# A change to a kernel

A Trainium2 kernel in raw Bass. Each change is traced through the code before it is run; then its result is given, and at the end why.

## The inputs

From the reference program:

~~~python
D_MODEL = 1024
BATCH = 1
SEQ = 256
DEPTH = 1
MEM_LEN = 256
EPS = 1e-6
LRU_WIDTH = 512
LRU_BLOCKS = 8
LRU_BLOCK = LRU_WIDTH // LRU_BLOCKS
CONV_WIDTH = 4
LRU_C = 8.0
MLA_HEADS = 8
QK_NOPE = 64
QK_ROPE = 32
QK_HEAD = QK_NOPE + QK_ROPE
V_DIM = 64
Q_LORA = 256
KV_LORA = 128
MLA_WIDTH = MLA_HEADS * V_DIM
ROPE_THETA = 10000.0
Q_BLOCK = 128
MIX_WIDTH = LRU_WIDTH + MLA_WIDTH
OFF_Y = LRU_WIDTH
OFF_CQ = 2 * LRU_WIDTH
OFF_CKV = OFF_CQ + Q_LORA
OFF_KR = OFF_CKV + KV_LORA
IN_COLS = OFF_KR + QK_ROPE
MEM_HEADS = 4
MEM_HEAD_DIM = 128
MEM_WIDTH = MEM_HEADS * MEM_HEAD_DIM
D_FF = 2816
FFN_CONV = 3
DEPTH_2 = 2
HEAD_DIM = 64
N_ATTN_HEADS = D_MODEL // HEAD_DIM
N_DIFF_HEADS = N_ATTN_HEADS // 4
DIL_GROUPS = ((128, 1), (512, 4), (2048, 16))
HEADS_PER_DIL = (N_ATTN_HEADS - N_DIFF_HEADS) // len(DIL_GROUPS)
N_DIL_HEADS = HEADS_PER_DIL * len(DIL_GROUPS)
DIL_WIDTH = N_DIL_HEADS * HEAD_DIM
DIFF_QK_DIM = HEAD_DIM // 2
DIFF_V_WIDTH = N_DIFF_HEADS * HEAD_DIM
def setup_inputs(seed=0):
    out = dict(first_inputs(seed))
    for name, value in second_inputs(seed + 1).items():
        if name != "x":
            out[name + "_2"] = value
    return out
def setup_inputs(seed=0):
    import zlib
    import numpy as np
    out = dict(_drawn_inputs(seed))
    spreads = {}
    factors = {'lru_b_a': 8.0,
     'lru_b_i': 8.0,
     'mem_attn_norm': 6.776,
     'mem_norm': 3.802,
     'mem_q_norm': 3.429,
     'mem_k_norm': 3.421,
     'ffn_conv_b': 3.707,
     'attn_norm_2': 2.848,
     'dil_q_gain_2': 8.0,
     'dil_k_gain_2': 8.0,
     'diff_q_gain_2': 8.0,
     'diff_k_gain_2': 5.434,
     'diff_lambda_q2_2': 6.539,
     'diff_lambda_k2_2': 2.824,
     'diff_out_gain_2': 24.886,
     'hgrn_norm_2': 33.785,
     'hgrn_out_gain_2': 109.476,
     'ffn_norm_2': 8.0,
     'moe_norm_2': 7.232}
    for name, (base, spread) in spreads.items():
        noise = np.random.default_rng([zlib.crc32(name.encode()), seed]).standard_normal(out[name].shape)
        drawn = base * np.exp(spread * noise) if base else spread * noise
        out[name] = __import__('jax').numpy.asarray(drawn.astype(out[name].dtype))
    for name, factor in factors.items():
        out[name] = (out[name] * factor).astype(out[name].dtype)
    return out
~~~

## The kernel

This version passes the check below. Parts that the changes do not touch are left out, as marked.

~~~python
import math
import numpy as np
import concourse.bass as bass
from concourse import mybir
F32 = mybir.dt.float32
I32 = mybir.dt.int32
U32 = mybir.dt.uint32
ALU = mybir.AluOpType
ACT = mybir.ActivationFunctionType
AX = mybir.AxisListType.X
P = 128
S = 256
WORK = 13312
TT = S // P
D = 1024
KD = D // P
EPS = 1e-6
# ... lines 18 to 24 stand in the diff
Q_LORA, KV_LORA, ROPE = 256, 128, 32
HEADS, NOPE, QK, VD = 8, 64, 96, 64
TAIL = Q_LORA + KV_LORA + ROPE
D_FF = 2816
# ... lines 29 to 33 left out
NE, FE = 8, 3584
ECH = FE // HALF
E_UNITS = 6 * ECH
# ... lines 37 to 39 left out
    at, out = 0, {}
# ... lines 41 to 44 left out
CONST, N_CONST = offsets([("ident", P), ("ones", P), ("inv_freq", ROPE // 2), ("reset", S),
# ... lines 46 to 61 left out
UNITS_AT, N_FIXED = offsets([("w_in_x", 2), ("w_in_tail", 2), ("w_in_y", 2), ("w_mem_kv", 4), ("w_uq", 1), ("w_ukv", 1), ("w_out", 4),
# ... lines 63 to 65 left out
N_UNITS = N_FIXED + NE * E_UNITS
FIRST_RAW = N_FIXED % RAW
assert E_UNITS % RAW == 0 and E_UNITS % SPLIT == 0
EXPERT_ORDER = []
for _c in range(ECH + 1):
    if _c < ECH:
        EXPERT_ORDER += [("gate", _c, 0), ("gate", _c, 1), ("up", _c, 0), ("up", _c, 1)]
    if _c > 0:
        EXPERT_ORDER += [("down", _c - 1, 0), ("down", _c - 1, 1)]
UNIT_OF = {u: j for j, u in enumerate(EXPERT_ORDER)}
NARROW_ORDER = []
for _c in range(ECH + 1):
    if _c < ECH:
        NARROW_ORDER += [("gate", _c, 0), ("up", _c, 0), ("gate", _c, 1), ("up", _c, 1)]
    if _c > 0:
        NARROW_ORDER += [("down", _c - 1, 0), ("down", _c - 1, 1)]
# ... lines 82 to 95 stand in the diff
M = 64
TURN = (0, 1, 2, 6, 3, 7, 4, 5)
OVER = 2 * NE
DIL_SLOPES = [2.0 ** (-8.0 * (h + 1) / 16) for h in range(16)]
NORMS = ["attn_norm", "mem_norm", "mem_attn_norm", "ffn_norm", "attn_norm_2", "ffn_norm_2", "hgrn_norm_2", "moe_norm_2"]
def build(nc, units_d, consts_d, cols_d, rows_d, lru_w_d, x_d, mem_d, pos_d, out_d):
    def sb(name, shape, dt=F32):
# ... lines 103 to 115 stand in the diff
    rows = sb("rows", [N_ROWS])
    pos = sb("pos", [TT], I32)
# ... lines 118 to 124 stand in the diff
    consts_r = nc.alloc_sbuf_tensor_at("consts_r", [P, N_CONST], F32R, offset=consts_at)
    ps = nc.alloc_psum_tensor("ps", [P, 8, HALF], F32)
    taken = [0]
    def tiny(n):
        taken[0] += n
        assert taken[0] <= 416
        return small[:, taken[0] - n:taken[0]]
    def area(at, *shape, of=None):
        n = int(np.prod(shape))
        assert at + n <= WORK
        v = (work if of is None else of)[:, at:at + n]
        if len(shape) == 2:
            v = v.rearrange("p (a b) -> p a b", a=shape[0])
# ... lines 138 to 143 stand in the diff
        return cols[:, COLS[name] + c:COLS[name] + c + n]
    def row(name, n):
        return rows[:, ROWS[name]:ROWS[name] + n]
# ... lines 147 to 149 left out
    SHARED = {
        "oT_hi": dict(mla=4, mem=2, attn=4, hgrn=4), "hid_hi": dict(ffn=FT, ffn2=FT), "hid": dict(ffn=FT, ffn2=FT, narrow=0),
# ... lines 152 to 154 left out
        "oT_ps": dict(mla=2, mem=2, attn=4, hgrn=4, narrow=0), "oT": dict(mla=4, mem=2, attn=4, hgrn=4),
# ... lines 156 to 158 left out
        "gu": dict(ffn=FT, ffn2=FT, narrow=0), "in_copied": dict(lru=8, mem=6), "in_read": dict(attn=12, hgrn=14),
        "first": dict(ffn=FT, ffn2=FT, narrow=0), "summed": dict(ffn=FT, ffn2=FT), "gated": dict(lru=1, hgrn=2), "product": dict(lru=2, ffn=FT, ffn2=FT),
        "in": dict(lru=8, mem=8, attn=16, hgrn=24), "gated_sigmoid": dict(ffn=FT, ffn2=FT, narrow=0), "gated_read": dict(ffn=FT, ffn2=FT),
# ... lines 162 to 168 left out
    def sem(name):
        shared = place.get(name, (name, 0))[0]
        if shared not in sems:
            sems[shared] = nc.alloc_semaphore(shared)
        return sems[shared]
    def reached(name, value):
        return sem(name), value + place.get(name, (name, 0))[1]
    def tile_of(name, i):
        return reached(name, 3 * (i // TT) + 2 + i % TT)
    raw_loaded = [sem(f"raw_loaded{i}") for i in range(RAW)] + [sem(name) for name in ("lru_w_loaded", "mem_loaded",)]
# ... lines 179 to 198 left out
    dist_at = CONST["dist"]
# ... lines 200 to 205 left out
    xn_flat = xn[:].rearrange("p t d -> p (t d)")
# ... lines 207 to 237 left out
    parts = [area(2048 * i, TT, D, of=work_r) for i in range(2)]
    before_b, ones_b = [work_b[:, 25600 + P * i:25600 + P * (i + 1)] for i in range(2)]
    sel_b = work_b[:, 25856:25856 + TT * NE].rearrange("p (t e) -> p t e", t=TT)
# ... lines 241 to 247 stand in the diff
    Gw = junk[:, 0:256].rearrange("p (t s) -> p t s", t=TT)
    slot, slot1, slot64 = const("slot", P), const("slot1", P), const("slot64", P)
    ey, yl = area(4608, HALF), area(5120, HALF)
# ... lines 251 to 313 left out
    dec = tiny(32)
    attn_ms, attn_std = junk[:, 128:208], junk[:, 208:288]
    rh, rl = sb("rh", [KD * NE], F32R), sb("rl", [KD * NE], F32R)
# ... lines 317 to 333 stand in the diff
    narrow_row_and_gate = junk[:, 478:482]
    over = sb("over", [1], I32)
    xsel = rcmp[1][:, 0:TT * NE].rearrange("p (t e) -> p t e", t=TT)
# ... lines 337 to 339 left out
    def narrow_after(g, c):
        return E_UNITS * g + (4 if c == 0 else 6 * c + 2)
    def group_of(g):
# ... lines 343 to 362 stand in the diff
    @block.tensor
    def _(pe):
        newest = [0]
        def unit(n):
            pe.wait_ge(sem("hi_made"), n + 1)
            newest[0] = n
            return wh[:, n % SPLIT, :], wl[:, n % SPLIT, :]
        def rest_made():
            pe.wait_ge(sem("lo_made"), newest[0] + 1)
# ... lines 372 to 1148 left out
        def group(g):
            wide, h, first_s, narrow_s = group_of(g)
            def wide_unit(what):
                j = UNIT_OF[what]
                pe.wait_ge(sem("hi_made"), N_FIXED + E_UNITS * h + j + 1)
                s = (N_FIXED + j) % SPLIT
                return by_k((wh[:, s, :], wl[:, s, :]), 4 if what[0] != "down" else 2, HALF if what[0] != "down" else D)
            def wide_rest(what):
                return lambda: pe.wait_ge(sem("lo_made"), N_FIXED + E_UNITS * h + UNIT_OF[what] + 1)
# ... lines 1158 to 1276 left out
        def expert(p, i):
# ... lines 1278 to 1283 left out
            def rest_of(what):
                return lambda: pe.wait_ge(sem("lo_made"), of(E_UNITS, N_FIXED + UNIT_OF[what] + 1))
            def unit_of(what):
                j = UNIT_OF[what]
                pe.wait_ge(sem("hi_made"), of(E_UNITS, N_FIXED + j + 1))
# ... lines 1289 to 1291 left out
            def down(d, half):
# ... lines 1293 to 1354 left out
        with nc.tensor.If(nc.tensor.value_load(over[0:1, 0:1], min_val=0, max_val=1)):
# ... lines 1356 to 1362 left out
    def _(sp_):
        sp_.dma_start(cols[:], cols_d).then_inc(sem("cols_loaded"), 16)
        for t in range(TT):
            sp_.dma_start(x[:, t, :], x_d[:, t, :]).then_inc(sem(f"x{t}_loaded"), 16)
        early = CONST["reset"]
# ... lines 1368 to 1374 stand in the diff
                sp_.wait_ge(sem("lo_made"), n - RAW + 1)
            load(n, n, units_d[n])
            if n == 2:
                sp_.dma_start(consts[:, early:CONST["dist"]], consts_d[:, early:CONST["dist"]]).then_inc(sem("consts_loaded"), 16)
            if n == 3:
                sp_.dma_start(lru_w[:], lru_w_d).then_inc(sem("lru_w_loaded"), 16)
            if n == RAW - 1:
# ... lines 1382 to 1392 stand in the diff
                sp_.wait_ge(*reached("narrow_gu", g * E_UNITS + NARROW_OF[what] + 1))
# ... lines 1394 to 1428 stand in the diff
        made = [0]
        def hi_to(m):
            for n in range(made[0], m):
# ... lines 1432 to 1438 stand in the diff
            src = mem if name == "mem_norm" else x
            if 0 in tiles:
                if name == "attn_norm":
                    pass
                elif name == "mem_norm":
                    act.wait_ge(*reached("mem_loaded", 16))
                elif name not in SCALED_LATER:
# ... lines 1446 to 1481 left out
        def scales(n):
            act.wait_ge(*reached("scale_ps", n))
            A(scale_row, ps[:, 4, 0:S], ACT.Copy).then_inc(sem("scale_row"), 1)
# ... lines 1485 to 1487 left out
        def attention(stage, between={}):
            heads, a = ATT_HEADS[stage], att[stage]
            n = len(heads)
            for i in range(n + 1):
                if i < n:
# ... lines 1493 to 1495 left out
                    for t in range(TT):
                        A(a["p"][i % 3][:, t * S:(t + 1) * S], ps[:, i % 2, t * S:(t + 1) * S], ACT.Exp,
                          bias=a["nmax"][:, 2 * i + t:2 * i + t + 1], scale=(a["scale"][:, t, i:i + 1] if a["scale"] is not None else 1.0),
                          accum_out=a["sum"][:, 2 * i + t:2 * i + t + 1]).then_inc(sem(stage + "_att_probs"), 1)
                j = i - 1
                if j >= 0:
# ... lines 1502 to 1506 left out
                    A(a["pT"][j % 2], ps[:, 2, :], ACT.Copy).then_inc(sem(stage + "_att_probsT"), 1)
                if i in between:
                    between[i]()
        def oT_high(stage, groups, gain=1.0):
# ... lines 1511 to 1518 left out
        def lru_in_copied(j):
            act.wait_ge(*reached("lru_in", j + 1))
            dst, b = (xrp[:, j, 3:3 + S], 4 + j) if j < LC else (yg[:, j - LC, :], j - LC + 2)
            A(dst, ps[:, b, 0:S], ACT.Copy).then_inc(sem("lru_in_copied"), 1)
        def mem_copied(j):
            act.wait_ge(*tile_of("mem_in", j))
            A((ek, ev, eq)[j // 2][:, j % 2, :], ps[:, 4 + j % 4, :], ACT.Copy).then_inc(sem("mem_in_copied"), 1)
# ... lines 1526 to 1535 left out
        for t in range(TT):
            act.wait_ge(*tile_of("tail", t))
            A(tail[:, t, :], ps[:, t, 0:TAIL], ACT.Copy).then_inc(sem("tail_copied"), 1)
# ... lines 1539 to 1561 left out
        A(z, z, ACT.Sigmoid, scale=2.0 * math.sqrt(2.0 / math.pi) * 0.044715).then_inc(sem("gelu_sig"), 1)
# ... lines 1563 to 1588 left out
        for t in range(TT):
            for h in range(2):
                act.wait_ge(*reached("mla_q", 2 * t + h + 1))
                A(mq[:, t * HEADS + 4 * h:t * HEADS + 4 * h + 4, :],
                  ps[:, 2 * t + h, 0:384].rearrange("p (a b) -> p a b", a=4), ACT.Copy).then_inc(sem("mla_q_copied"), 1)
# ... lines 1594 to 1599 left out
        for t in range(TT):
            for h in range(2):
# ... lines 1602 to 1604 left out
                A(mv[:, t, h * 256:(h + 1) * 256].rearrange("p (a b) -> p a b", a=4), kv[:, :, NOPE:NOPE + VD],
                  ACT.Copy).then_inc(sem("mla_kv_copied"), 1)
# ... lines 1607 to 1622 left out
        A(hTh[:, 0:LC, :], th[0][:], ACT.Copy).then_inc(sem("lru_hi"), 1)
# ... lines 1624 to 1645 left out
        def mem_query(u):
            act.wait_ge(*reached("mem_in", 7 + u))
            A(eq[:, :, S * u:S * (u + 1)], ps[:, 4 + u, :].rearrange("p (t c) -> p t c", t=TT),
              ACT.Copy).then_inc(sem("mem_in_copied"), 1)
# ... lines 1650 to 1653 left out
        def mem_exponentials(i):
# ... lines 1655 to 1658 left out
            for t in range(TT):
                A(a["p"][i % 3][:, t * S:(t + 1) * S], ps[:, i % 2, t * S:(t + 1) * S], ACT.Exp,
                  bias=a["nmax"][:, 2 * i + t:2 * i + t + 1], scale=mem_scale(i)[:, t:t + 1],
                  accum_out=a["sum"][:, 2 * i + t:2 * i + t + 1]).then_inc(sem("mem_att_probs"), 1)
        def mem_probsT(i):
# ... lines 1664 to 1666 left out
            A(att["mem"]["pT"][i % 2], ps[:, 2, :], ACT.Copy).then_inc(sem("mem_att_probsT"), 1)
        def mem_oT_high(g):
            act.wait_ge(*reached("mem_oT_ps", g + 1))
            A(hTh[:, 2 * g:2 * g + 2, :], ps[:, MEM_OT[g], :].rearrange("p (a b) -> p a b", a=2),
              ACT.Copy).then_inc(sem("mem_oT_hi"), 1)
# ... lines 1672 to 1694 left out
        for f in range(FT + 2):
            if f < FT:
                act.wait_ge(*reached("ffn_gu", f + 1))
                b = 2 * (f % 2)
                A(gu[f % 2], ps[:, b:b + 2, 0:S], ACT.Copy).then_inc(sem("ffn_first"), 1)
# ... lines 1700 to 1712 left out
            if f >= 2:
                j = f - 2
                act.wait_ge(*reached("ffn_product", j + 1))
                A(hidh[:, j, :], sg[j % 4], ACT.Copy).then_inc(sem("ffn_hid_hi"), 1)
        hi_to(UNITS_AT["attn_w_in"] + 2)
        norm("attn_norm_2", UNITS_AT["attn_w_in"] + 3)
        at = UNITS_AT["attn_w_in"]
# ... lines 1720 to 1746 left out
        def turned(j):
# ... lines 1748 to 1750 left out
            A(apT[j % 2][:], ps[:, PT_BANK, 0:DIST_W], ACT.Copy).then_inc(sem("dil_att_probsT"), 1)
        def attn_oT_high(n):
            act.wait_ge(*reached("attn_oT_ps", n + 1))
            A(oTh[n], ps[:, QT_BANK, :].rearrange("p (a b) -> p a b", a=2), ACT.Copy).then_inc(sem("attn_oT_hi"), 1)
# ... lines 1755 to 1842 left out
        for f in range(FT + 2):
            if f < FT:
                b = 2 * (f % 2)
                act.wait_ge(*reached("ffn2_gu", f + 1))
                A(gu2[f % 4], ps[:, b:b + 2, 0:S], ACT.Copy).then_inc(sem("ffn2_first"), 1)
# ... lines 1848 to 1851 left out
            if 1 <= f <= FT:
                j = f - 1
                act.wait_ge(*reached("ffn2_product", j + 1))
                A(hidh[:, j, :], sg[j % 4], ACT.Copy).then_inc(sem("ffn2_hid_hi"), 1)
        hi_to(UNITS_AT["hgrn_w_in"] + 2)
        A(rh[:], col("moe_w_router_2", 0, KD * NE), ACT.Copy).then_inc(sem("router_hi"), 1)
# ... lines 1858 to 1861 left out
        at = UNITS_AT["hgrn_w_in"]
# ... lines 1863 to 1871 left out
        def values(half, t):
            act.wait_ge(*reached("hgrn_in", (9, 21)[half] + t))
            A(gv[half][:, t, :], ps[:, t, :], ACT.Copy).then_inc(sem("hgrn_in_read"), 1)
# ... lines 1875 to 1897 left out
        def keys_turned(half, b):
# ... lines 1899 to 1901 left out
            A(kstT[:, 2 * b:2 * b + 2, :], ps[:, 5 - b, :].rearrange("p (a c) -> p a c", a=2),
              ACT.Copy).then_inc(sem("hgrn_keysT_copied"), 1)
# ... lines 1904 to 1914 left out
        def out_turned(half, b):
            act.wait_ge(*reached("hgrn_oT_ps", 2 * half + b + 1))
# ... lines 1917 to 1984 left out
        for h in range(2):
            cs = slice(h * HALF, (h + 1) * HALF)
            for t in range(TT):
                A(parts[0][:, t, cs], x[:, t, cs], ACT.Copy, scale=token_scale[:, t:t + 1]).then_inc(sem("tokens_part"), 1)
# ... lines 1989 to 1995 left out
        def group(g):
            wide, h, first_s, narrow_s = group_of(g)
            wide_next = g + 1 < NG and GROUPS[g + 1][0] is not None
            def hi(j, g=g):
                n = STREAM_AT[g, 0, EXPERT_ORDER[j]]
                act.wait_ge(*raw_of(n))
                act.wait_ge(sem("unit_used"), E_UNITS * group_of(g)[1] + j + 1)
                A(wh[:, (N_FIXED + j) % SPLIT, :], raw_at(n), ACT.Copy).then_inc(sem("hi_made"), 1)
            def wide_silu(c):
                act.wait_ge(sem("unit_used"), E_UNITS * h + UNIT_OF["gate", c, 1] + 1 + SPLIT)
                act.wait_ge(sem("hidden"), ECH * h + c + 2)
                A(esg, ps[:, 0, :], ACT.Silu).then_inc(sem("gate_silu"), 1)
            def hidden_high(c):
                act.wait_ge(sem("hidden_transposed"), ECH * h + c + 1)
                A(ehh[c % 2][:], ps[:, 2, :].rearrange("p (a b) -> p a b", a=4), ACT.Copy).then_inc(sem("hidden_hi"), 1)
            def narrow_read(c):
# ... lines 2012 to 2014 left out
                A(ey, ps[:, 3, :], ACT.Copy).then_inc(sem("narrow_first"), 1)
# ... lines 2016 to 2019 left out
            for c in range(ECH):
# ... lines 2021 to 2034 left out
                if c == 3:
# ... lines 2036 to 2038 left out
                    A(both_rows_and_gates[:, o], ps[:, 2, o], ACT.Copy).then_inc(sem("bank7_free"), 2)
                if wide:
                    hidden_high(c)
                if wide and c == ECH - 1:
                    act.wait_ge(sem("unit_used"), E_UNITS * (h + 1) + SPLIT)
# ... lines 2044 to 2060 left out
            act.wait_ge(*reached("narrow_gu", E_UNITS * (g + 1)))
            A(yl, ps[:, 7, :], ACT.Copy, scale=narrow_row_and_gate[:, 3:4]).then_inc(sem("y_scaled"), 2)
        def over_experts():
            with nc.scalar.Fori(0, NE) as p:
                for i in range(2):
                    expert(p, i)
        def expert(p, i):
# ... lines 2068 to 2070 left out
                return p * (2 * m) + (NE * m + i * m + n)
            def bank7(k):
                return p * 6 + (6 * NG + k)
            def hi(j):
# ... lines 2075 to 2081 stand in the diff
            for q, (what, c, half) in enumerate(EXPERT_ORDER):
                if what == "up" and half == 1:
                    act.wait_ge(sem("unit_used"), of(E_UNITS, q + 1 + SPLIT))
                    act.wait_ge(sem("hidden"), of(ECH, c + 2))
                    A(esg, ps[:, 2 * (c % 2), :], ACT.Silu).then_inc(sem("gate_silu"), 1)
                if what == "down" and c == ECH - 2 and half == 0:
                    act.wait_ge(sem("bank7_full"), bank7(5 + i))
                    act.wait_ge(sem("out_written"), every(16, 16 * TT))
                    A(slot_row_and_gate, ps[:, 7, 0:4], ACT.Copy).then_inc(sem("bank7_free"), 1)
                if q == E_UNITS - 1:
                    act.wait_ge(sem("bank7_free"), bank7(5 + i))
                    act.wait_ge(sem("unit_used"), of(E_UNITS, E_UNITS + SPLIT))
                    for h in range(2):
                        A(y[:, h * HALF:(h + 1) * HALF], ps[:, 4 + h, :], ACT.Copy,
                          scale=slot_row_and_gate[:, 3:4]).then_inc(sem("y_scaled"), 1)
                if what == "down" and c == ECH - 2 and half == 0:
                    hidden_high(ECH - 1)
                if what == "down" and c == ECH - 1 and half == 0 and i == 1:
                    for r in range(4):
                        tokens_high(r, bank7(7 + r), width=S)
                hi(q + SPLIT)
                if what == "gate" and half == 1 and c > 0:
# ... lines 2104 to 2109 left out
        with nc.scalar.If(nc.scalar.value_load(over[0:1, 0:1], min_val=0, max_val=1)):
            for r in range(4):
                tokens_high(r, NG * 6 + 1 + r, width=S)
# ... lines 2113 to 2119 stand in the diff
        G_ = nc.gpsimd
        G_.memset(junk[:], 1.0).then_inc(sem("idle_columns"), 1)
        pool.wait_ge(*reached("mla_kv", 4))
        pool.dma_start(consts[:, CONST["dist"]:], consts_d[:, CONST["dist"]:]).then_inc(sem("dist_loaded"), 16)
        pool.wait_ge(*reached("hgrn_oT_ps", 4))
        pool.wait_ge(sem("consts_loaded"), 16)
        G_.tensor_copy(before_b, const("before", P)).then_inc(sem("masks"), 1)
# ... lines 2127 to 2151 left out
        for g, (wide, narrow) in enumerate(GROUPS):
# ... lines 2153 to 2157 left out
        with nc.gpsimd.If(nc.gpsimd.value_load(over[0:1, 0:1], min_val=0, max_val=1)):
            for e in range(NE, NE + OVER):
                add_rows(e, TT + e, 6 * NG + (e - NE) // 2 * 6 + 5 + e % 2)
            pool.wait_ge(sem("out_written"), 16 * (TT + NE + OVER))
    @block.vector
    def _(dve):
        V = nc.vector
# ... lines 2165 to 2169 left out
        def settle():
            step(V.tensor_copy(lam4[:, 7:8], ones[:, 0:1]))
        made = [0]
# ... lines 2173 to 2179 stand in the diff
            for g in range(groups):
                dve.wait_ge(*reached(stage + "_oT_hi", g + 1))
                V.scalar_tensor_tensor(out=hTl[:, 2 * g:2 * g + 2, :], in0=ps[:, g, :].rearrange("p (a b) -> p a b", a=2),
                                       scalar=gain, in1=hTh[:, 2 * g:2 * g + 2, :].bitcast(F32), op0=ALU.mult,
                                       op1=ALU.subtract).then_inc(sem(stage + "_oT"), 1)
        def tile_mean(name, t):
            i = NORM_OF[name]
            dve.wait_ge(*reached("norm_ssq", 2 * i + t + 1))
            V.tensor_scalar(msum[:, 2 * i + t:2 * i + t + 1], ssq[:, 2 * i + t:2 * i + t + 1], 1.0 / D, EPS, ALU.mult,
                            ALU.add).then_inc(sem("norm_ms"), 1)
        def tile_rows(name, t):
# ... lines 2191 to 2193 left out
            V.tensor_scalar(xn[:, t, :], x[:, t, :], rstd[:, 2 * i + t:2 * i + t + 1], None, ALU.mult).then_inc(sem("norm_xn"), 1)
# ... lines 2195 to 2301 left out
        step(V.scalar_tensor_tensor(out=sp["p"], in0=sp["p"], scalar=1.0, in1=sp["s"], op0=ALU.add, op1=ALU.mult))
        step(V.tensor_scalar(sp["c"], sp["c"], 0.0, -8.0, ALU.max, ALU.mult))
        V.scalar_tensor_tensor(out=sp["out"], in0=sp["p"], scalar=-16.0, in1=sp["c"], op0=ALU.mult,
                               op1=ALU.add).then_inc(sem("softplus"), 1)
# ... lines 2306 to 2365 left out
        V.scalar_tensor_tensor(out=z, in0=z, scalar=1.0 / 0.044715, in1=yg[:], op0=ALU.add,
                               op1=ALU.mult).then_inc(sem("gelu_z"), 1)
# ... lines 2368 to 2578 left out
        at = UNITS_AT["attn_w_in"]
# ... lines 2580 to 2600 left out
        def biased(i):
            _, _, _, dist, slope, n = score_of(i)
# ... lines 2603 to 2789 left out
        at = UNITS_AT["hgrn_w_in"]
# ... lines 2791 to 2982 left out
        V.scalar_tensor_tensor(out=tmp, in0=before_in, scalar=1.0, in1=sel, op0=ALU.add, op1=ALU.mult)
        step(V.scalar_tensor_tensor(out=load_of, in0=total, scalar=1.0, in1=const("others", NE), op0=ALU.add, op1=ALU.mult))
# ... lines 2985 to 3002 left out
        step(V.tensor_tensor(sums, by_turn, const("unit0", NE).unsqueeze(1).to_broadcast(one_each), ALU.mult))
        step(V.tensor_reduce(in_turn_of, sums, AX, ALU.add))
        V.tensor_copy(order[:], in_turn_of).then_inc(sem("ordered"), 1)
# ... lines 3006 to 3071 left out
        def weigh(e, by, weights=Gw, rows_by=row_and_gate):
            for t in range(TT):
                V.tensor_scalar(weights[:, t, :], by, places[:, bass.ds(e, 1), t], None, ALU.is_equal)
            V.tensor_copy(rows_by[:, :, 3], gates[:, bass.ds(e, 1), :]).then_inc(sem("weighted"), 1)
        def group(g):
            wide, h, first_s, narrow_s = group_of(g)
            wide_next = g + 1 < NG and GROUPS[g + 1][0] is not None
            def lo(j, g=g):
                s = (N_FIXED + j) % SPLIT
                dve.wait_ge(sem("hi_made"), N_FIXED + E_UNITS * group_of(g)[1] + j + 1)
                V.tensor_tensor(wl[:, s, :], raw_at(STREAM_AT[g, 0, EXPERT_ORDER[j]]), wh[:, s, :].bitcast(F32),
                                ALU.subtract).then_inc(sem("lo_made"), 1)
            def wide_hidden(c):
                dve.wait_ge(sem("gate_silu"), ECH * h + c + 1)
                dve.wait_ge(sem("unit_used"), E_UNITS * h + UNIT_OF["up", c, 1] + 1 + SPLIT)
                V.tensor_tensor(eh[c % 2], esg, ps[:, 1, :], ALU.mult).then_inc(sem("hidden"), 1)
# ... lines 3088 to 3133 left out
            for j in range(SPLIT - 1) if wide_next else ():
                lo(j, g + 1)
            narrow_hidden(ECH - 1)
            if wide_next:
                lo(SPLIT - 1, g + 1)
            for q in (2, 3):
                next_tokens(q)
        def over_experts():
            with nc.vector.Fori(0, NE) as p:
                for i in range(2):
                    expert(p, i)
        def expert(p, i):
            def of(m, n):
                return p * (2 * m) + (NH * m + i * m + n)
            def bank7(k):
                return p * 6 + (6 * NG + k)
# ... lines 3150 to 3156 stand in the diff
                V.tensor_tensor(ehl[c % 2][:], ps[:, 6, :].rearrange("p (a b) -> p a b", a=4),
                                ehh[c % 2][:].bitcast(F32), ALU.subtract).then_inc(sem("expert_hid"), 1)
            lo(SPLIT - 1)
            for q, (what, c, half) in enumerate(EXPERT_ORDER):
                if what == "up" and half == 1:
# ... lines 3162 to 3164 left out
                    V.tensor_tensor(eh[c % 2], esg, ps[:, 2 * (c % 2) + 1, :], ALU.mult).then_inc(sem("hidden"), 1)
                if what == "down" and c == ECH - 2 and half == 0:
                    hidden_low(ECH - 1)
                if (what, c, half) in (("up", ECH - 1, 1), ("down", ECH - 2, 0)):
                    lo(q - 1 + SPLIT)
                if q < E_UNITS - 2 and (what, c) != ("up", ECH - 1):
                    lo(q + SPLIT)
                if what == "gate" and half == 1 and c > 0:
                    hidden_low(c - 1)
                if q == 12:
                    dve.wait_ge(sem("bank7_full"), bank7(4 + i))
                    weigh(p * 2 + (NE + i), slot)
# ... lines 3177 to 3181 left out
            lo(E_UNITS - 2 + SPLIT)
        for g in range(NG):
            group(g)
        with nc.vector.If(nc.vector.value_load(over[0:1, 0:1], min_val=0, max_val=1)):
            dve.wait_ge(sem("bank7_full"), NG * 6)
            over_tables()
            choose(NE)
            for r in range(4):
                tokens_low(r, NH * 4 + 1 + r, wide=True)
# ... lines 3191 to 3197 stand in the diff
def constants():
    c = np.zeros((P, N_CONST), np.float32)
    def put(name, v):
        v = np.asarray(v, np.float32).reshape(P, -1)
        c[:, CONST[name]:CONST[name] + v.shape[1]] = v
    p = np.arange(P)
    put("ident", np.eye(P))
    put("ones", np.ones((P, P)))
    put("inv_freq", np.broadcast_to(10000.0 ** (-np.arange(0, ROPE, 2) / ROPE), (P, ROPE // 2)))
    put("reset", np.broadcast_to(np.arange(S) % CHUNK != 0, (P, S)))
    put("chunk_causal", (p[:, None] % CHUNK) <= (p[None, :] % CHUNK))
    put("slot", np.broadcast_to(p, (P, P)))
    put("before", p[:, None] < p[None, :])
    put("slot1", np.broadcast_to(p + 1, (P, P)))
# ... lines 3212 to 3218 stand in the diff
    put("out_row", np.concatenate([row, 2 * row, 2 * row + 1], axis=2))
    put("tie", np.broadcast_to((np.arange(NE)[None, :] < np.arange(NE)[:, None]).reshape(1, -1), (P, NE * NE)))
    dist = []
    for window, dilation in ((128, 1), (512, 4), (2048, 16), (S, 1)):
        for t in range(TT):
            gap = (t * P + p)[:, None] - np.arange(P * (t + 1))[None, :]
            dist.append(np.where((gap >= 0) & (gap % dilation == 0) & (gap <= window), gap, FAR))
    put("dist", np.concatenate(dist, axis=1))
    return c
def by_feature(v, n):
    return np.moveaxis(np.asarray(v, np.float32).reshape(-1, n, P), 2, 0).reshape(P, -1)
def k_tiles(w):
    k, n = w.shape
    return w.reshape(k // P, P, n).transpose(1, 0, 2).reshape(P, -1)
def lay_out(a):
    f = {k: np.asarray(v) for k, v in a.items()}
    cols = np.zeros((P, N_COLS), np.float32)
    for name in COLS:
        v = f[name]
        n = {"ffn_conv_w": 2 * FT, "ffn_conv_b": 2 * FT}.get(name, max(1, v.shape[-1] // P))
        if name in ("dil_q_gain_2", "dil_k_gain_2", "diff_q_gain_2", "diff_k_gain_2"):
            m = np.tile(v.reshape(-1), P // v.size)[:, None]
        elif name in ("mla_q_norm", "mla_k_norm"):
            m = np.pad(v.reshape(-1), (0, P - v.size))[:, None]
        elif name == "moe_w_router_2":
            m = k_tiles(v[0])
        else:
            m = by_feature(v, n)
        cols[:, COLS[name]:COLS[name] + m.shape[1]] = m
    rows = np.zeros((1, N_ROWS), np.float32)
    for name in ROWS:
        rows[0, ROWS[name]:ROWS[name] + f[name].size] = f[name].reshape(-1)
# ... lines 3251 to 3256 stand in the diff
    def by_halves(at, w, width=HALF):
        for j in range(w.shape[1] // width):
            for half in range(2):
                put(at + 2 * j + half, k_tiles(w[half * HALF:(half + 1) * HALF, j * width:(j + 1) * width]))
    def by_rows(at, w):
        for j in range(w.shape[0] // S):
            put(at + j, k_tiles(w[j * S:(j + 1) * S]))
# ... lines 3264 to 3268 left out
    put(U["w_uq"], k_tiles(f["w_uq"][0]))
    put(U["w_ukv"], k_tiles(f["w_ukv"][0]))
# ... lines 3271 to 3275 left out
    for name, gate, up in (("w_up", w_up[:, :D_FF], w_up[:, D_FF:]),
                           ("ffn_gate_up", f["ffn_w_gate_2"][0], f["ffn_w_up_2"][0])):
# ... lines 3278 to 3282 left out
    for j in range(4):
# ... lines 3284 to 3287 left out
        put(U["attn_w_in"] + 3 * j + 2, np.concatenate([w_attn[k, :, v0:v0 + 256] for k in range(KD)], axis=1))
    by_rows(U["attn_w_out"], np.roll(f["attn_w_out_2"][0], S, axis=0))
    by_rows(U["ffn_w_down"], f["ffn_w_down_2"][0])
    w_hg = f["hgrn_w_in_2"][0]
    for half in range(2):
        cut = slice(half * HALF, (half + 1) * HALF)
        wq, wf, wv, wg = [w_hg[:, D * i:D * (i + 1)][:, cut] for i in range(4)]
# ... lines 3295 to 3300 left out
    for e in range(NE):
        for j, (what, c, half) in enumerate(EXPERT_ORDER):
            w = f[f"moe_w_{what}_2"][0, e]
            if what == "down":
# ... lines 3305 to 3311 stand in the diff
        for d in range(2):
            for c in range(LC):
                for b in range(2):
                    gates[64 * b:64 * b + 64, d, i, c, 64 * b:64 * b + 64] = w[d, 2 * c + b]
    def token_major(v):
        return np.ascontiguousarray(v.reshape(TT, P, -1).transpose(1, 0, 2))
    return {"units": units, "consts": constants(), "cols": cols, "rows": rows,
            "lru_w": gates.reshape(P, 16, P), "x": token_major(f["x"]),
            "mem": token_major(f["mem"]),
            "pos": np.ascontiguousarray(f["positions"].reshape(TT, P).T.astype(np.int32))}
def kernel(**inputs):
# ... lines 3323 to 3326 left out
    args = [nc.dram_tensor("in_" + name, a.shape, mybir.dt.from_np(a.dtype), kind="ExternalInput").ap()
# ... lines 3328 to 3333 left out
~~~

## The check

Each version is built for the chip and then run in the instruction-level simulator with its race detector on. The run must end, and the outputs must be finite and agree with the reference within bounds. A version can fail by a data race, a semaphore race, a deadlock, NaN or inf, wrong values, a read of memory that it has not written, or a refusal by the build. The simulator fills memory that was never written with NaN and refuses most reads of bytes that still belong to an earlier tile.

## Change 1, to the kernel above

~~~diff
--- before.py
+++ after.py
@@ -18,7 +18,7 @@
 HALF = 512
 UNIT = 2048
 RAW = 7
-RING = RAW + 2
+RING = RAW + 3
 SPLIT = 3
 LRU_W = 512
 LC = LRU_W // P
@@ -82,14 +82,21 @@
 NARROW_OF = {u: j for j, u in enumerate(NARROW_ORDER)}
 GROUPS = ((0, 1), (None, 2), (3, 4), (5, 6), (None, 7))
 NG, NH = len(GROUPS), sum(_w is not None for _w, _ in GROUPS)
-STREAM = [(0, 0, _u) for _u in EXPERT_ORDER[:SPLIT]]
+NARROW_IN_PAIRS = []
+for _c in range(ECH + 1):
+    if _c < ECH:
+        NARROW_IN_PAIRS += [("gate", _c, 0), ("gate", _c, 1), ("up", _c, 0), ("up", _c, 1)]
+    if _c > 0:
+        NARROW_IN_PAIRS += [("down", _c - 1, 0), ("down", _c - 1, 1)]
+AHEAD = 4
+STREAM = [(0, 0, _u) for _u in EXPERT_ORDER[:AHEAD]]
 for _g, (_w, _) in enumerate(GROUPS):
     for _c in range(ECH):
-        _at = 6 * _c + (1 if _c == 0 else -2) + (2 if _c == 0 else 3)
+        _at = AHEAD if _c == 0 else 2 + 6 * _c
         _wide = EXPERT_ORDER[_at:_at + (4 if _c == 0 else 6)] if _w is not None else []
-        STREAM += [(_g, 0, _u) for _u in _wide] + [(_g, 1, _u) for _u in NARROW_ORDER if _u[1] == _c - (_u[0] == "down")]
+        STREAM += [(_g, 0, _u) for _u in _wide] + [(_g, 1, _u) for _u in NARROW_IN_PAIRS if _u[1] == _c - (_u[0] == "down")]
     if _g + 1 < NG and GROUPS[_g + 1][0] is not None:
-        STREAM += [(_g + 1, 0, _u) for _u in EXPERT_ORDER[:SPLIT]]
+        STREAM += [(_g + 1, 0, _u) for _u in EXPERT_ORDER[:AHEAD]]
     STREAM += [(_g, 1, ("down", ECH - 1, _h)) for _h in range(2)]
 STREAM_AT = {_u: N_FIXED + _n for _n, _u in enumerate(STREAM)}
 assert len(STREAM) == len(STREAM_AT) == NE * E_UNITS
@@ -103,13 +110,12 @@
         return nc.alloc_sbuf_tensor(name, [P] + shape, dt)
     wh = sb("wh", [SPLIT, UNIT], F32R)
     wl = sb("wl", [SPLIT, UNIT], F32R)
-    x = sb("x", [TT, D])
     hT_at = nc.sbuf_base
     hT_both = sb("hT_both", [2, KD, S], F32R)
     hTh, hTl = hT_both[:, 0, :, :], hT_both[:, 1, :, :]
-    xn = sb("xn", [TT, D])
     work_at = nc.sbuf_base
     work = sb("work", [WORK])
+    x = sb("x", [TT, D])
     consts_at = nc.sbuf_base
     consts = sb("consts", [N_CONST])
     cols = sb("cols", [N_COLS])
@@ -118,7 +124,11 @@
     junk = sb("junk", [HALF])
     small = sb("small", [416])
     sb("pad", [(-nc.sbuf_base % 128) // 4])
+    raw_base = nc.sbuf_base
     raw = sb("raw", [RAW, UNIT])
+    xn = sb("xn", [TT, D])
+    raw_and_xn = nc.alloc_sbuf_tensor_at("raw_and_xn", [P, RAW + 1, UNIT], F32, offset=raw_base)
+    work_and_x = nc.alloc_sbuf_tensor_at("work_and_x", [P, 2, UNIT], F32, offset=work_at + 4 * (WORK - UNIT))
     hTh_f, hTl_f = [nc.alloc_sbuf_tensor_at(f"hT_f{i}", [P, KD, S], F32, offset=hT_at + 4 * KD * S * i) for i in range(2)]
     work_r = nc.alloc_sbuf_tensor_at("work_r", [P, WORK], F32R, offset=work_at)
     work_b = nc.alloc_sbuf_tensor_at("work_b", [P, 2 * WORK], mybir.dt.bfloat16, offset=work_at)
@@ -138,6 +148,9 @@
         if len(shape) == 3:
             v = v.rearrange("p (a b c) -> p a b c", a=shape[0], b=shape[1])
         return v
+    def routing_area(at, *shape):
+        v = consts[:, CONST["dist"] + at:CONST["dist"] + at + int(np.prod(shape))]
+        return v if len(shape) == 1 else v.rearrange("p (a b) -> p a b", a=shape[0])
     def const(name, n, at=0):
         return consts[:, CONST[name] + at:CONST[name] + at + n]
     def col(name, c, n=1):
@@ -241,7 +254,7 @@
     ehh = [area(8192 + 512 * b, 4, P, of=work_r) for b in range(2)]
     ehl = [area(9216 + 512 * b, 4, P, of=work_r) for b in range(2)]
     eh = [area(10240 + 512 * b, HALF) for b in range(2)]
-    esg = area(11264, HALF)
+    esg = consts[:, dist_at:dist_at + HALF]
     y = area(6144, D)
     TOKEN_BANKS, LATER_BANKS = (7, 2, 3, 1), (0, 1, 6, 2)
     G = area(4096, TT, 2 * P, of=work_r)
@@ -317,17 +330,17 @@
     alpha = sb("alpha", [2, 24])
     rt = junk[:, 328:408].rearrange("p (i t e) -> p i t e", i=5, t=TT)
     logitsT = work[0:NE, 12992:12992 + S]
-    rcmp = [area(12288 + 128 * i, TT * NE * NE) for i in range(2)]
-    slots = area(11776, NE + OVER + 2, TT)
-    places = area(11828, NE + OVER, TT)
-    gates = area(11876, NE + OVER, TT)
-    by_turn = area(11924, NE, NE)
-    place_of, gate_of = area(11988, TT, NE), area(12004, TT, NE)
-    load_of, turn_of, in_turn_of = area(12020, NE), area(12028, NE), area(12036, NE)
+    rcmp = [routing_area(HALF + 128 * i, TT * NE * NE) for i in range(2)]
+    slots = routing_area(768, NE + OVER + 2, TT)
+    places = routing_area(820, NE + OVER, TT)
+    gates = routing_area(868, NE + OVER, TT)
+    by_turn = routing_area(916, NE, NE)
+    place_of, gate_of = routing_area(980, TT, NE), routing_area(996, TT, NE)
+    load_of, turn_of, in_turn_of = routing_area(1012, NE), routing_area(1020, NE), routing_area(1028, NE)
     order = sb("order", [NE], I32)
     counted_slots = junk[:, 442:466].rearrange("p (i e) -> p i e", i=TT + 1)
     row_and_gate = junk[:, 466:474].rearrange("p (t c) -> p t c", t=TT)
-    narrow_weights, narrow_rows = area(7680, TT, P), area(12044, TT, 4)
+    narrow_weights, narrow_rows = area(7680, TT, P), routing_area(1036, TT, 4)
     both_rows_and_gates = junk[:, 474:482]
     slot_row_and_gate = junk[:, 474:478]
     out_row = sb("out_row", [3], U32)
@@ -343,20 +356,29 @@
         wide, narrow = GROUPS[g]
         before = sum(w is not None for w, _ in GROUPS[:g])
         return wide is not None, before, narrow - (wide is not None), narrow
+    def raw_slot(n):
+        return raw[:, (n - N_FIXED) % RAW, :]
     def slot_of(n):
         m = (n - N_FIXED) % RING
         return n % RAW if n < N_FIXED else (N_FIXED + m) % RAW if m < RAW else m
     def fixed_loads(slot):
         return len(range(slot, N_FIXED, RAW)) if slot < RAW else 1
+    FIRST_PAIR = N_FIXED + RAW + 1
+    def signal_of(n):
+        return slot_of(n if n < FIRST_PAIR else n - (n - N_FIXED) % 2)
     def raw_of(n):
-        return raw_loaded[slot_of(n)], 16 * (fixed_loads(slot_of(n)) + (n - N_FIXED) // RING + 1)
+        return raw_loaded[signal_of(n)], 16 * (fixed_loads(signal_of(n)) + (n - N_FIXED) // RING + 1)
     def raw_again(j):
         slot = (N_FIXED + j) % RAW
-        before = sum(slot_of(n) == slot for n in range(N_FIXED, N_UNITS))
+        before = len([n for n in range(N_FIXED, N_UNITS)
+                      if signal_of(n) == slot and (n < FIRST_PAIR or (n - N_FIXED) % 2 == 0)])
         return raw_loaded[slot], 16 * (fixed_loads(slot) + before + j // RAW + 1)
-    spare = [xn_flat, x[:].rearrange("p t d -> p (t d)")]
     def raw_at(n):
-        return raw[:, slot_of(n), :] if slot_of(n) < RAW else spare[slot_of(n) - RAW]
+        m = (n - N_FIXED) % RING
+        return raw_and_xn[:, m, :] if m <= RAW else work_and_x[:, m - RAW - 1, :]
+    def raw_pair(n):
+        m = (n - N_FIXED) % RING
+        return (raw_and_xn[:, m:m + 2, :] if m < RAW else work_and_x[:]).rearrange("p a n -> p (a n)")
     def counted(ins, name, by=1):
         counts[name] = counts.get(name, 0) + by
         ins.then_inc(sem(name), by)
@@ -1368,7 +1390,7 @@
         sp_.dma_start(consts[:, 0:early], consts_d[:, 0:early]).then_inc(sem("params"), 16)
         sp_.dma_start(pos[:], pos_d).then_inc(sem("params"), 16)
         def load(n, slot_n, source):
-            sp_.dma_start(raw[:, slot_n % RAW, :], source).then_inc(raw_loaded[slot_n % RAW], 16)
+            sp_.dma_start(raw_slot(slot_n), source).then_inc(raw_loaded[slot_n % RAW], 16)
         head = RAW + FIRST_RAW
         for n in range(head):
             if n >= RAW:
@@ -1382,11 +1404,17 @@
                 sp_.wait_ge(*reached("norm_transposed", 4))
                 sp_.dma_start(mem[:], mem_d).then_inc(sem("mem_loaded"), 16)
                 sp_.dma_start(rows[:], rows_d.partition_broadcast(P)).then_inc(sem("rows_loaded"), 16)
-        assert (N_FIXED + RAW - head) % RAW == 0 and all(u[:2] == (0, 0) for u in STREAM[:RAW])
-        with nc.sync.Fori(0, (N_FIXED + RAW - head) // RAW) as g:
+        pairs_d = units_d.rearrange("(a b) p n -> a (b p n)", b=2).rearrange("a (p m) -> a p m", p=P)
+        def of_pair(pair, half):
+            return pairs_d[pair][:, half * UNIT:(half + 1) * UNIT]
+        assert (N_FIXED - head) % RAW == 0 and STREAM[:RAW + 1] == [(0, 0, u) for u in EXPERT_ORDER[:RAW + 1]]
+        with nc.sync.Fori(0, (N_FIXED - head) // RAW) as g:
             for j in range(RAW):
                 sp_.wait_ge(sem("lo_made"), g * RAW + (head + j - RAW + 1))
                 load(None, head + j, units_d[g * RAW + (head + j)])
+        for n in range(N_FIXED, N_FIXED + RAW):
+            sp_.wait_ge(sem("lo_made"), n - RAW + 1)
+            load(None, n, of_pair(n // 2, n % 2))
         def freed(n):
             g, narrow, what = STREAM[n - N_FIXED]
             if narrow:
@@ -1394,35 +1422,44 @@
             else:
                 sp_.wait_ge(sem("lo_made"), N_FIXED + group_of(g)[1] * E_UNITS + UNIT_OF[what] + 1)
         sp_.wait_ge(sem("ordered"), 1)
-        at = [nc.sync.value_load(order[0:1, s:s + 1], min_val=N_FIXED, max_val=N_FIXED + (NE - 1) * E_UNITS) for s in range(NE)]
-        for n in range(N_FIXED + RAW, N_UNITS):
+        at = [nc.sync.value_load(order[0:1, s:s + 1], min_val=N_FIXED // 2, max_val=(N_FIXED + (NE - 1) * E_UNITS) // 2) for s in range(NE)]
+        sp_.wait_ge(*reached("hgrn_oT_ps", 4))
+        n = N_FIXED + RAW
+        sp_.dma_start(raw_at(n), of_pair(at[0] + RAW // 2, RAW % 2)).then_inc(raw_loaded[signal_of(n)], 16)
+        for n in range(FIRST_PAIR, N_UNITS, 2):
             g, narrow, what = STREAM[n - N_FIXED]
+            assert what[2] == 0 and STREAM[n + 1 - N_FIXED] == (g, narrow, (what[0], what[1], 1))
             if n - RING >= N_FIXED:
-                freed(n - RING)
-            elif n == N_FIXED + RAW:
-                sp_.wait_ge(*reached("hgrn_oT_ps", 4))
+                for overwritten in (n - RING, n - RING + 1):
+                    freed(overwritten)
             else:
                 sp_.wait_ge(sem("out_written"), 16 * TT)
                 sp_.wait_ge(sem("tokens_left"), 2)
-            sp_.dma_start(raw_at(n), units_d[at[GROUPS[g][narrow]] + UNIT_OF[what]]).then_inc(raw_loaded[slot_of(n)], 16)
+            sp_.dma_start(raw_pair(n), pairs_d[at[GROUPS[g][narrow]] + UNIT_OF[what] // 2]).then_inc(raw_loaded[signal_of(n)], 16)
         def again(n, before, source):
             sp_.wait_ge(sem("lo_made"), before)
-            load(None, n, units_d[source])
+            load(None, n, source)
         sp_.wait_ge(sem("routed"), 1)
         with nc.sync.If(nc.sync.value_load(over[0:1, 0:1], min_val=0, max_val=1)):
             sp_.wait_ge(*reached("narrow_gu", NG * E_UNITS))
             made_before = N_FIXED + NH * E_UNITS
-            groups = NE * E_UNITS // RAW
-            for j in range(RAW):
-                load(None, N_UNITS + j, units_d[N_FIXED + j])
+            twice = 2 * RAW
+            groups = NE * E_UNITS // twice
+            for j in range(twice):
+                if j < RAW:
+                    load(None, N_UNITS + j, of_pair((N_FIXED + j) // 2, j % 2))
+                else:
+                    again(N_UNITS + j, made_before + j - RAW + 1, of_pair((N_FIXED + j) // 2, j % 2))
             with nc.sync.Fori(1, groups) as g:
-                for j in range(RAW):
-                    again(N_UNITS + j, g * RAW + (made_before + j - RAW + 1), g * RAW + (N_FIXED + j))
+                for j in range(twice):
+                    again(N_UNITS + j, g * twice + (made_before + j - RAW + 1),
+                          of_pair(g * RAW + (N_FIXED + j) // 2, j % 2))
             with nc.sync.Fori(0, groups) as g:
-                for j in range(RAW):
-                    again(N_UNITS + j, g * RAW + (made_before + NE * E_UNITS + j - RAW + 1), g * RAW + (N_FIXED + j))
+                for j in range(twice):
+                    again(N_UNITS + j, g * twice + (made_before + NE * E_UNITS + j - RAW + 1),
+                          of_pair(g * RAW + (N_FIXED + j) // 2, j % 2))
             for j in range(SPLIT):
-                again(N_UNITS + j, made_before + OVER * E_UNITS + j - RAW + 1, N_FIXED + j)
+                again(N_UNITS + j, made_before + OVER * E_UNITS + j - RAW + 1, of_pair((N_FIXED + j) // 2, j % 2))
     @block.scalar
     def _(act):
         A = nc.scalar.activation
@@ -1432,7 +1469,7 @@
                 act.wait_ge(raw_loaded[n % RAW], 16 * (n // RAW + 1))
                 if n >= SPLIT:
                     act.wait_ge(*released[n - SPLIT])
-                A(wh[:, n % SPLIT, :], raw[:, n % RAW, :], ACT.Copy).then_inc(sem("hi_made"), 1)
+                A(wh[:, n % SPLIT, :], raw_slot(n), ACT.Copy).then_inc(sem("hi_made"), 1)
             made[0] = max(made[0], m)
         def norm_stats(name, tiles=range(TT), last=True):
             i = NORM_OF[name]
@@ -2075,7 +2112,7 @@
                 n = N_FIXED + j
                 act.wait_ge(raw_again(j)[0], p * (32 * E_UNITS // RAW) + raw_again(i * E_UNITS + j)[1])
                 act.wait_ge(sem("unit_used"), of(E_UNITS, j + 1))
-                A(wh[:, n % SPLIT, :], raw[:, n % RAW, :], ACT.Copy).then_inc(sem("hi_made"), 1)
+                A(wh[:, n % SPLIT, :], raw_slot(n), ACT.Copy).then_inc(sem("hi_made"), 1)
             def hidden_high(c):
                 act.wait_ge(sem("hidden_transposed"), of(ECH, c + 1))
                 A(ehh[c % 2][:], ps[:, 6, :].rearrange("p (a b) -> p a b", a=4), ACT.Copy).then_inc(sem("hidden_hi"), 1)
@@ -2113,7 +2150,7 @@
             for n in range(N_UNITS, N_UNITS + SPLIT):
                 act.wait_ge(*raw_again(n - N_UNITS))
                 act.wait_ge(sem("unit_used"), NH * E_UNITS + n - N_UNITS + 1)
-                A(wh[:, n % SPLIT, :], raw[:, n % RAW, :], ACT.Copy).then_inc(sem("hi_made"), 1)
+                A(wh[:, n % SPLIT, :], raw_slot(n), ACT.Copy).then_inc(sem("hi_made"), 1)
             over_experts()
     @block.gpsimd
     def _(pool):
@@ -2173,7 +2210,7 @@
         def lo_to(m):
             for n in range(made[0], m):
                 dve.wait_ge(sem("hi_made"), n + 1)
-                V.tensor_tensor(wl[:, n % SPLIT, :], raw[:, n % RAW, :], wh[:, n % SPLIT, :].bitcast(F32),
+                V.tensor_tensor(wl[:, n % SPLIT, :], raw_slot(n), wh[:, n % SPLIT, :].bitcast(F32),
                                 ALU.subtract).then_inc(sem("lo_made"), 1)
             made[0] = max(made[0], m)
         def oT_low(stage, groups, gain=1.0):
@@ -3150,7 +3187,7 @@
             def lo(j):
                 n = N_FIXED + j
                 dve.wait_ge(sem("hi_made"), of(E_UNITS, n + 1))
-                V.tensor_tensor(wl[:, n % SPLIT, :], raw[:, n % RAW, :], wh[:, n % SPLIT, :].bitcast(F32),
+                V.tensor_tensor(wl[:, n % SPLIT, :], raw_slot(n), wh[:, n % SPLIT, :].bitcast(F32),
                                 ALU.subtract).then_inc(sem("lo_made"), 1)
             def hidden_low(c):
                 dve.wait_ge(sem("hidden_hi"), of(ECH, c + 1))
@@ -3191,7 +3228,7 @@
             for j in range(SPLIT - 1):
                 n = N_UNITS + j
                 dve.wait_ge(sem("hi_made"), N_FIXED + NH * E_UNITS + j + 1)
-                V.tensor_tensor(wl[:, n % SPLIT, :], raw[:, n % RAW, :], wh[:, n % SPLIT, :].bitcast(F32),
+                V.tensor_tensor(wl[:, n % SPLIT, :], raw_slot(n), wh[:, n % SPLIT, :].bitcast(F32),
                                 ALU.subtract).then_inc(sem("lo_made"), 1)
             over_experts()
     block_cm.__exit__(None, None, None)
@@ -3212,7 +3249,7 @@
     put("slot64", np.broadcast_to(p % M, (P, P)))
     put("others", np.broadcast_to(np.arange(NE) > 0, (P, NE)))
     put("turn", np.broadcast_to(TURN, (P, NE)))
-    put("unit0", np.broadcast_to(N_FIXED + E_UNITS * np.arange(NE), (P, NE)))
+    put("unit0", np.broadcast_to((N_FIXED + E_UNITS * np.arange(NE)) // 2, (P, NE)))
     put("cap", np.broadcast_to([P if e in [w for w, _ in GROUPS] else M for e in range(NE)], (P, NE)))
     put("token", p[:, None] + P * np.arange(TT)[None, :])
     row = (TT * p[:, None] + np.arange(TT)[None, :])[:, :, None]
@@ -3251,6 +3288,8 @@
     units = np.zeros((N_UNITS, P, UNIT), np.float32)
     def put(n, m):
         units[n, :, 0:m.shape[1]] = m
+    def put_pair(n, m):
+        units[n:n + 2].reshape(P, 2, UNIT)[:, :, :] = np.stack(m, axis=1)
     def by_columns(at, w):
         for j in range(w.shape[1] // S):
             put(at + j, k_tiles(w[:, j * S:(j + 1) * S]))
@@ -3305,7 +3344,9 @@
                 w = w[c * HALF + half * S:c * HALF + (half + 1) * S]
             else:
                 w = w[half * HALF:(half + 1) * HALF, c * HALF:(c + 1) * HALF]
-            put(N_FIXED + e * E_UNITS + j, k_tiles(w))
+            beside = [k_tiles(w)] if half == 0 else beside + [k_tiles(w)]
+            if half == 1:
+                put_pair(N_FIXED + e * E_UNITS + j - 1, beside)
     gates = np.zeros((P, 2, 2, LC, P), np.float32)
     for i, name in enumerate(("lru_w_a", "lru_w_i")):
         w = f[name][0]
~~~

### Trace

1. The diff in order.
 - RING goes from 9 to 10.
 - STREAM gets AHEAD=4, a NARROW_IN_PAIRS order and a new `_at`.
 - SBUF: `x` moves behind `work`, `xn` behind `raw`; aliases `raw_and_xn` and `work_and_x` appear.
 - `routing_area` puts routing tables in `consts` from "dist"; `esg` moves there too.
 - `raw_slot`, `signal_of`, `raw_of`, `raw_again`, `raw_at`, `raw_pair` are new or changed.
 - SP: fixed loads, seven loads in the new layout, one single, then pairs; the overflow loops run in steps of 14.
 - ACT and DVE: `raw_slot(n)` replaces `raw[:, n % RAW, :]`.
 - Host: "unit0" is halved; expert units are stored by pairs.

2. Constants. ECH = 3584/512 = 7 and E_UNITS = 42. The assert gives 42 % 7 = 0 and 42 % 3 = 0. N_UNITS = N_FIXED + 336. FIRST_RAW = N_FIXED % 7 and head = 7 + FIRST_RAW, so N_FIXED - head is a multiple of 7, as the assert wants.

3. Does `raw_slot` agree with the old slot for fixed units? `raw_slot(n)` is (n - N_FIXED) % 7, while the semaphore stays `slot_n % RAW`. With r = N_FIXED % 7, buffer = (n - r) % 7, a constant rotation of the semaphore index. Load, `hi_to` and `lo_to` all use `raw_slot`, so fixed units are consistent. In the Fori, `load(None, head + j, ...)` gives buffer (head + j - N_FIXED) % 7 = j, and trip g has the same residue. Any other reader of `raw[...]` would be in left-out lines; none printed.

4. Is `of_pair(n // 2, n % 2)` the right data? That needs N_FIXED even. Host `put_pair(N_FIXED + e*42 + j - 1, ...)` with j odd starts at N_FIXED + an even number. `units_d.rearrange("(a b) p n -> a (b p n)", b=2)` pairs 2a, 2a+1. N_FIXED comes from a list partly left out. `unit0` divides by 2 and value_load has `min_val=N_FIXED // 2`. If odd, pairing would be plainly broken. The assert `what[2] == 0` does not depend on it. N_UNITS must also be even for the rearrange, and N_UNITS = N_FIXED + 336, so an odd N_FIXED would be refused there. The printed part is 2+2+2+4+1+1+4 = 16; the rest is hidden. This stays unproven but the halving looks exact only for even. In `put_pair`, `units[n:n+2].reshape(P, 2, UNIT)` is a view of contiguous memory, so the write lands.

5. Layout of a pair: flat 2·128·2048 floats as [128, 4096], row p holding unit A then unit B. `raw_pair` writes [128, 4096] over slots m and m+1. `of_pair(pair, half)` slices half*2048. `np.stack(m, axis=1)` gives (P, 2, UNIT); k_tiles of gate is 4×512 = 2048 and of down is 2×1024 = 2048, full width. Consistent.

6. STREAM. Prefix: 4 units of expert 0. EXPERT_ORDER: c=0 occupies 0..3; c=1: gate, gate, up, up, down0, down0 at 4..9; then each c has six, and the tail down6 at 40, 41. For c=0, `_at`=4, four units 4..7; c=1: `_at`=8, six units 8..13; c=6: `_at`=38, 38..41 by slicing. 4+4+30+4 = 42 distinct. The narrow list skips c=7's downs, appended last. NARROW filter at c: gate, up of c and down of c-1, six; c=0 four; 4+36+2 = 42. The length assert holds. STREAM[:8] = 0..3 then 4..7, as the assert asks. FIRST_PAIR = N_FIXED + 8, every block is even, so pairs are aligned.

7. Ring slots. RING = 10: m 0..6 raw, 7 xn, 8 and 9 `work_and_x`. Pairs at m = 8, 0, 2, 4, 6; m=6 covers raw[6] and xn, adjacent if `xn` directly follows `raw` (raw is 57344 bytes, a multiple of 32). `work_and_x` starts at work word 13312 - 2048 = 11264, so slot 8 is work[11264:13312] and slot 9 is x (x 8192 bytes directly after). So old users of work 11264 onward must move: `esg` (11264), the tables (11776..12052) and rcmp (12288) did.
   `logitsT = work[0:NE, 12992:13248]` stays, and it is used before routing ends.

8. What orders the first pair (m=8, n = N_FIXED+8) against those users? It waits `out_written` 16*TT and `tokens_left` 2, and at first "ordered" 1, and `hgrn_oT_ps`. Logits precede "ordered", which follows from them. Tokens parts use `parts` at work words 0..4096 and x; `tokens_left` 2 is after x's reads, as before for x in old slot 8. Among the work areas used after that, `G` at 4096, `y` at 6144, `narrow_weights` at 7680, `ehh` 8192, `ehl` 9216 and `eh` 10240..11264 all lie below 11264. `before_b` and `ones_b`, bf16 25600..25856, are float words 12800..12928, and `sel_b` 25856 to 25872 is words 12928..12936. Those bf16 masks are inside slot 8. Their use is the ranking matmul, feeding the places and `total`, hence before "ordered" (turn from load_of from total). `before_in` is also from those matmuls. `ones_b` likewise. Over-tables run later: `over_tables()` on DVE, left out; `xsel` uses rcmp, now in consts.

9. Consts "dist" space: 512 for esg, rcmp 512..768, slots 768 + 26*2 = 820, places 48 → 868, gates 916, by_turn 980, 996, 1012, 1020, 1028, 1036 + 8 = 1044. Dist width: 4 × (128 + 256) = 1536, so it fits. Is dist dead by then? It feeds dilated attention bias; routing comes after hgrn. `dist_loaded` was awaited by that use, so the load is complete. The tables' writer is DVE, the same engine that reads dist in `biased`. `esg` is written by ACT after `hidden` waits, later still. const("tie") and "out_row" sit elsewhere, before or after dist; the load splits at CONST["dist"]: to the end, so dist is last.

10. The `xn` slot, n = N_FIXED+7: waits "ordered" and `hgrn_oT_ps` 4, as the old first spare load did. Address `at[0] + 3`, half 1: unit 7 of expert order, up c=1 half 1. Correct. Signal: n < FIRST_PAIR, slot_of gives m=7 → index 7. raw_loaded has RAW + 2 entries, the two last named `lru_w_loaded` and `mem_loaded`; index 7 is lru_w with fixed 1: wait 16*(1+0+1) = 32. Good. For m=8 index 8: 32. m=9 maps to 8 through n-1.

11. Signals for m=6 pair at n = N_FIXED+16: index (N_FIXED+6)%7, value 16*(fixed + 1 + 1): earlier single increment at N_FIXED+6 gives fixed+1. Good. Unit N_FIXED+17 (m=7): signal_of(n-1), (n-N_FIXED)//10 = 1, same value. For m=1, n = N_FIXED+11: signal slot m=0, value fixed+2; right. Slot 1's single at N_FIXED+1: own semaphore, fixed+1.
    `fixed_loads(slot)` counts n<N_FIXED with n%7 = slot, consistent with the load index.

12. `raw_again`: `before` counts loads with signal slot: n<FIRST_PAIR, or even. Value + j//7 + 1. Overflow loads use `load(None, N_UNITS + j)`: semaphore (N_UNITS+j)%7 = (N_FIXED+j)%7 as 336%7 = 0. Good. Buffer (336+j)%7 = j%7, and the ACT/DVE side reads `raw_slot(N_FIXED+j)`. Agreed.

13. Overflow loops: twice=14, groups = 336/14 = 24. Trip g: made_before + 14g + j - 6, source pair 7g + (N_FIXED+j)//2, half j%2. j=13: pair +6, half 1. Exact. Last SPLIT loads, fine. Each unit comes twice in the over path: two Foris of whole tables as before.

14. Freeing and deadlock. The pair at n waits on n-10 and n-9. Do consumers need loads out of stream order? ACT consumes wide by EXPERT_ORDER and PE narrow by NARROW_ORDER (gate0, up0, gate1, up1) while loads go gate, gate, up, up. PE direct use of narrow raw: needs up0 (third) before releasing gate1; the ring has room for 10. In group 0: loaded 0..9 are wide 0..7 and narrow 8, 9 (gate 0,0/0,1). Narrow up c=0 is n=10,11, needing wide 0 and 1 lo-made; these come early. Wide 8..13 at n = 12..17 need n-10 = 2..7 lo-made: wide 2..7. Wide `lo` 6, 7 run after wide use 3, 4; does PE reach those before narrow up? Narrow c=0 runs after about wide 4 units in counting, needing n=8..11, which need only wide 0, 1. Narrow down c=0 and gate c=1 at n = 18..23 need n = 8..13: narrow c=0 and wide 8, 9, 10, 11. narrow_after(c=1) = 8. Wide 8..11 are split by then through SPLIT 3 ahead (wide 8 used → 11 made). Narrow c=1 pair list n = 18..23: the pair n=22 needs 12, 13 = wide 8, 9 lo-made. lo 9 needs wl slot of unit 6 free, so used 7; before narrow c=1 (after 10 wide) that holds. Steady state: six wide then six narrow; narrow c pair last needs wide from 10 back, i.e. the first four of the block's... with block 6+6, narrow last pair at offset 10, 11 needs offset 0, 1 of the wide; offsets 6..9 need the previous narrow's last four. Next wide offsets 0..5 need offsets 2..7, wide rest and the first narrow pair. Wide order used at c vs 2+6c: unit 8..13 wide needed by SPLIT-ahead hi up to 8+3. Closes, given `freed` for narrow uses NARROW_OF, as the narrow gate1/up0 swap stays within ten.

15. Group without wide: narrow only, 42 units; at its end the prefix of 4 next wide units comes before last downs. The DVE `lo(j, g+1)` takes three. Prefix unit 4 (index 3) waits for the next group's own lo; last downs sit after it and need n-10, narrow units. After that next wide 4.. need earlier ones, including narrow_last downs already released. Next-group n at offset +10 from prefix index 3 needs lo of unit 3, produced after use of unit 0 of that group. Group 1 narrow c=0 (n from last downs+...) closes the same way.

16. `order` values: min_val N_FIXED//2, and host unit0 matches. `at` max is (N_FIXED+294)//2, plus 20 at most, in bounds. The value `V.tensor_copy(order[:], in_turn_of)` is fp32 to int32, exact.

17. Space: no tensor grows; the aliases reuse bytes. Pad precedes `raw`; xn follows. `hT_f`, `work_r` offsets use their own bases. Good.

18. Forecast. Riskiest is the pair into work[11264:13312] and x, against masks, `logitsT` and old tables there; "ordered", `out_written` and `tokens_left` close the printed users, while users of high `work` in left-out lines cannot be checked. A pass is expected, with a race on slot 8 or a stall in the ring as the alternatives.

Verdict before the run: it passes the check (chance of passing: 75 in 100).

### Result

The version read memory that it had not written, or went out of bounds.

~~~text
RuntimeError: Attempt to read data for sbuf tensor raw_and_xn_49 (id: 20) accessed memory that's potentially conflicting with
  - raw (line 110, 
~~~

## Trying a fix

The message refuses a read through `raw_and_xn` of bytes that still belong to `raw`; "line 110" is where `sb` allocates `raw`, and the message is cut after it. The seven loads for `N_FIXED` to `N_FIXED + 6` go through `load`, whose destination `raw_slot` is a view of `raw`. Yet in `group` `hi` reads units 3 to 6 and `lo` units 2 to 6 of the first expert through `raw_at`, which the change turned from `raw` into `raw_and_xn`. No pair has yet been written over them through the alias. A repair must write and read these slots under one tensor. Sending `raw_slot` through `raw_and_xn` does so for every printed use at once: fixed loads, `hi_to`, `lo_to` and the overflow path, whose readers would otherwise meet the same mixture.

~~~diff
--- before.py
+++ after.py
@@ -358,5 +358,5 @@
         return wide is not None, before, narrow - (wide is not None), narrow
     def raw_slot(n):
-        return raw[:, (n - N_FIXED) % RAW, :]
+        return raw_and_xn[:, (n - N_FIXED) % RAW, :]
     def slot_of(n):
         m = (n - N_FIXED) % RING
~~~

Slots 0 to 6 have the same addresses, shape and dtype under both names, so no space total or semaphore count moves, and each printed load and read of a slot now uses `raw_and_xn`. Slots 8 and 9 are already written and read through `work_and_x`. What remains is a fault that the refusal hid: a left-out reader of `raw`, an older user of `work` from word 11264 on, or a stall in the ring of ten. A pass is more likely than not. Chance of passing: 77 in 100.

The patched version passed the check.

The run confirms that one name for slots 0 to 6 ends the refusal, and that the ring of ten finishes in the simulator; the patched version was not run on a chip. Bytes and order stay as they were, so the patch only quiets the check and gives up nothing. That in `group` `hi` starts at unit 3 and `lo` at unit 2 rests on left-out lines. "would otherwise meet the same mixture" is false of the failing version, whose overflow loads and readers both use `raw_slot`.

## Why change 1 failed

The rule comes from the stated check: most reads are refused while their bytes still belong to another tensor. Before the change `raw_at` returned views of `raw`, or of `xn` and `x` through `spare`, so loads and reads shared a name. By the printed offsets the bytes are the same under both names, and `raw_of` already orders each load before its read. Only the checker objects.

The trace in hindsight. Of the two aliases step 7 asked only whether `xn` directly follows `raw` and `x` directly follows `work`, and which older users of `work` had to move, and step 17 said "the aliases reuse bytes" and closed with "Good." Both took equal addresses to be enough. Neither asked under which tensor name the first seven units are written, and under which they are read.

Step 3 checked the `raw_slot` readers `hi_to` and `lo_to`, where the names match, but did not carry the check to the group readers `raw_at(n)` and `raw_at(STREAM_AT[g, 0, EXPERT_ORDER[j]])`. It looked for other readers by the spelling `raw[...]`, and these two printed calls reach the same bytes without it.

The stall or slot 8 race that step 18 offered as alternatives was not what the run met, and the patched version, which leaves both the ring and slot 8 alone, passed. The slot arithmetic in steps 7, 10 and 11 holds on a recount. Step 14 has a slip that the failure did not turn on: the units at n = 18 to 23 need n = 8 to 13, which are narrow c=0 and wide 8 and 9 only, not "wide 8, 9, 10, 11".

To carry over. When a change adds a second tensor at the address of an existing one, list for each read through the new name which name its bytes were last written under; matching addresses and semaphores do not satisfy this checker.
